# A change to a kernel

A Trainium2 kernel in raw Bass. Each change is traced through the code before it is run; then its result is given, and at the end why.

## The inputs

From the reference program:

~~~python
D_MODEL = 1024
BATCH = 1
SEQ = 256
DEPTH = 1
HEAD_DIM = 64
SB_HEADS = 8
SB_WIDTH = SB_HEADS * HEAD_DIM
RG_BLOCKS = 4
RG_BLOCK_DIM = 64
RG_WIDTH = RG_BLOCKS * RG_BLOCK_DIM
CA_HEADS = 4
CA_WIDTH = CA_HEADS * HEAD_DIM
D_MIX = SB_WIDTH + RG_WIDTH + CA_WIDTH
D_IN = 3 * SB_WIDTH + 2 * RG_WIDTH + CA_WIDTH
IN_SPLITS = (SB_WIDTH, 2 * SB_WIDTH, 3 * SB_WIDTH, 3 * SB_WIDTH + RG_WIDTH, 3 * SB_WIDTH + 2 * RG_WIDTH)
MEM_LEN = 256
CONV_WIDTH = 4
LRU_C = 8.0
SB_BLOCK = 128
N_EXPERTS = 64
TOP_K = 8
N_GROUPS = 8
TOPK_GROUPS = 4
D_EXPERT = 256
D_SHARED = 256
ROUTED_SCALE = 2.5
RMS_EPS = 1e-6
kernel_name = 'hybrid_stickbreak_rglru_memxattn_moe'
_drawn_inputs = setup_inputs
def setup_inputs(seed: int = 0) -> dict:
    key = jax.random.key(seed)
    ks = jax.random.split(key, 28)
    f = jnp.float32
    L = DEPTH
    def nrm(k, shape, fan_in):
        return jax.random.normal(k, shape, f) * fan_in ** -0.5
    def gain(k, shape):
        return 1.0 + 0.02 * jax.random.normal(k, shape, f)
    def small(k, shape):
        return 0.02 * jax.random.normal(k, shape, f)
    u = jax.random.uniform(ks[11], (L, RG_WIDTH), f, 0.9, 0.999)
    a0 = u ** (1.0 / LRU_C)
    lru_lambda = jnp.log(a0) - jnp.log1p(-a0)
    return {
        'x': jax.random.normal(ks[0], (BATCH, SEQ, D_MODEL), f),
        'mem': jax.random.normal(ks[1], (BATCH, MEM_LEN, D_MODEL), f),
        'norm_mix_g': gain(ks[2], (L, D_MODEL)),
        'norm_mem_g': gain(ks[3], (L, D_MODEL)),
        'w_in': nrm(ks[4], (L, D_MODEL, D_IN), D_MODEL),
        'conv_w': nrm(ks[5], (L, CONV_WIDTH, RG_WIDTH), CONV_WIDTH),
        'conv_b': small(ks[6], (L, RG_WIDTH)),
        'w_rgate': nrm(ks[7], (L, RG_BLOCKS, RG_BLOCK_DIM, RG_BLOCK_DIM), RG_BLOCK_DIM),
        'b_rgate': small(ks[8], (L, RG_WIDTH)),
        'w_igate': nrm(ks[9], (L, RG_BLOCKS, RG_BLOCK_DIM, RG_BLOCK_DIM), RG_BLOCK_DIM),
        'b_igate': small(ks[10], (L, RG_WIDTH)),
        'lru_lambda': lru_lambda,
        'w_mem_kv': nrm(ks[12], (L, D_MODEL, 2 * CA_WIDTH), D_MODEL),
        'q_norm_g': gain(ks[13], (L, HEAD_DIM)),
        'k_norm_g': gain(ks[14], (L, HEAD_DIM)),
        'g_out_sb': gain(ks[15], (L, SB_WIDTH)),
        'g_out_rg': gain(ks[16], (L, RG_WIDTH)),
        'g_out_ca': gain(ks[17], (L, CA_WIDTH)),
        'w_out': nrm(ks[18], (L, D_MIX, D_MODEL), D_MIX),
        'norm_ffn_g': gain(ks[19], (L, D_MODEL)),
        'w_router': nrm(ks[20], (L, D_MODEL, N_EXPERTS), D_MODEL),
        'router_bias': 0.01 * jax.random.normal(ks[21], (L, N_EXPERTS), f),
        'w_gate_e': nrm(ks[22], (L, N_EXPERTS, D_MODEL, D_EXPERT), D_MODEL),
        'w_up_e': nrm(ks[23], (L, N_EXPERTS, D_MODEL, D_EXPERT), D_MODEL),
        'w_down_e': nrm(ks[24], (L, N_EXPERTS, D_EXPERT, D_MODEL), D_EXPERT),
        'w_gate_sh': nrm(ks[25], (L, D_MODEL, D_SHARED), D_MODEL),
        'w_up_sh': nrm(ks[26], (L, D_MODEL, D_SHARED), D_MODEL),
        'w_down_sh': nrm(ks[27], (L, D_SHARED, D_MODEL), D_SHARED),
    }
def setup_inputs(seed=0):
    import zlib
    import numpy as np
    out = dict(_drawn_inputs(seed))
    spreads = {}
    factors = {'b_rgate': 3.591, 'b_igate': 2.779}
    for name, (base, spread) in spreads.items():
        noise = np.random.default_rng([zlib.crc32(name.encode()), seed]).standard_normal(out[name].shape)
        drawn = base * np.exp(spread * noise) if base else spread * noise
        out[name] = __import__('jax').numpy.asarray(drawn.astype(out[name].dtype))
    for name, factor in factors.items():
        out[name] = (out[name] * factor).astype(out[name].dtype)
    return out
~~~

## The kernel

This version passes the check below. Parts that the changes do not touch are left out, as marked.

~~~python
import concourse.bass as bass
from concourse import mybir
from contextlib import ExitStack
def hybrid_decoder_layer(
    nc: bass.Bass,
    x, x_t, mem, mem_t, vec_t, w_qk, w_v, w_rest, w_mem, wg_t, w_out, norm_ffn_g, w_router, router_bias,
    w_gate_e, w_up_e, w_down_e, w_gate_sh, w_up_sh, w_down_sh, out,
):
    F32, F32R, BF16, I32 = mybir.dt.float32, mybir.dt.float32r, mybir.dt.bfloat16, mybir.dt.int32
    ALU = mybir.AluOpType
    ACT = mybir.ActivationFunctionType
    AX = mybir.AxisListType
    P = 128
    _, SEQ, D = x.shape
    NT = SEQ // P
    KD = D // P
    HD = 64
    SB, RG, CA = 512, 256, 256
    SB_HEADS, CA_HEADS = SB // HD, CA // HD
    NE, GROUPS, DE = w_router.shape[2], 8, w_gate_e.shape[3]
# ... lines 21 to 23 left out
    FIXED, HALF, TABLE = 6, 30, 8
    STEPS, SHARED, RESIDUAL = KD // 2, 11, 14
    EPS = 1e-6
# ... lines 27 to 37 left out
    for i, kind in enumerate(kinds):
# ... lines 39 to 51 left out
    loads, freed_cells = [("gate", 0), ("up", 0)], []
    for g in groups:
        loads += [(part, e) for part in ("gate", "up", "down") for e in g.experts]
        freed_cells += [(part, e, g.index) for part in ("gate", "up") for e in g.experts]
        if g.index == 0:
            freed_cells += [("gate", 0, 0), ("up", 0, 0)]
        freed_cells += [("down", e, g.index) for e in g.experts]
# ... lines 59 to 65 stand in the diff
        cell_of[load] = cell_of[part, e]
        fill_of[load] = fill_of[part, e] + 1
        taken_from[load] = (part, e, at_group)
    fills_in_all = [max(fill_of[load] for load in loads if cell_of[load] == i) for i in range(CELLS)]
    KB = 1024
    base = (nc.sbuf_base + 31) // 32 * 32
    o_ring = base
    o_more = o_ring + 96 * KB
    o_A = o_more + 16 * KB
    o_R = o_A + 32 * KB
    o_V = o_R + 24 * KB
    o_O = o_V + 16 * KB
    def at(name, offset, shape, dt=F32):
        return nc.alloc_sbuf_tensor_at(name, shape, dt, offset=offset)
# ... lines 80 to 89 left out
    cell_at = [o_ring + 8 * KB * i for i in range(12)] + [o_A + 16 * KB, o_A + 24 * KB, o_R + 8 * KB, o_O + 8 * KB, o_more, o_more + 8 * KB]
    cell_gu = [at(f"cell_gu{i}", cell_at[i], [P, KD, DE]) for i in range(CELLS)]
    cell_d = [at(f"cell_d{i}", cell_at[i], [P, KH, D]) for i in range(CELLS)]
    s_gu = at("s_gu", cell_at[0], [P, 2, KD, DE])
    xT_in = at("xT_in", o_ring, [P, KD, SEQ])
    memT_in = at("memT_in", o_ring + 8 * KB, [P, KD, SEQ])
    x_in = at("x_in", o_ring + 56 * KB, [P, NT, D])
# ... lines 97 to 102 stand in the diff
    memT_lo = at("memT_lo", o_A + 24 * KB, [P, KD, SEQ], F32R)
    w_kv_lo = at("w_kv_lo", o_ring + 72 * KB, [P, KD, 2 * CA], F32R)
    w_kv = at("w_kv", o_ring + 72 * KB, [P, KD, 2 * CA])
    ca_raw = at("ca_raw", o_ring + 64 * KB, [P, 2, NT, CA])
# ... lines 107 to 117 stand in the diff
    rg_a = r("rg_a", [P, 2, SEQ])
    rg_t = r("rg_t", [P, 2, SEQ])
    rg_u = r("rg_u", [P, 2, SEQ])
    y_sq = at("y_sq", o_R + 16 * KB, [P, KD, SEQ])
    x1_sq = at("x1_sq", o_R + 8 * KB, [P, D])
# ... lines 123 to 129 left out
    NZ = 3 * P
    beta = [r(f"beta{b}", [P, NZ]) for b in range(2)]
    keep = [r(f"keep{b}", [P, NZ]) for b in range(2)]
    rest = [r(f"rest{b}", [P, NZ + 2]) for b in range(2)]
# ... lines 134 to 145 left out
    gate = r("gate", [P, 2, SEQ])
    qkca = r("qkca", [P, 4, SEQ])
# ... lines 148 to 153 stand in the diff
    g_ffn = at("g_ffn", o_O + 12 * KB + 2080 + 2 * KB, [P, D])
    rt = Space(o_O + 8 * KB)
# ... lines 156 to 193 left out
    caps = at("caps", r.offset + 4 * NE, [P, NE])
# ... lines 195 to 204 left out
    stat = r("stat", [P, 16])
# ... lines 206 to 209 left out
    ca_rs = r("ca_rs", [P, 2, NT, CA_HEADS])
    g_rs = r("g_rs", [P, 3, NT])
    grp = r("grp", [P, NT, 16])
    row = r("row", [P, 1])
# ... lines 214 to 216 left out
    before = r("before", [P, NE])
# ... lines 218 to 221 left out
    MIX, MEM, GOUT, CW, CB, BR, BI, LAM, QN, KN = 0, 8, 16, 24, 32, 34, 36, 38, 40, 41
    with ExitStack() as ctx:
        ps = ctx.enter_context(nc.psum_tensor("ps", [P, 8, 512], F32))
        U, T, Y, ACC = 0, 1, (2, 3), (4, 5, 6, 7)
        (
            xT_loaded, memT_loaded, x_loaded, mem_loaded, vec_loaded, wg_loaded, wV_loaded, kv_loaded, wo_loaded, x1_loaded,
            gffn_loaded, rt_loaded, rb_loaded, consts, zeroed, ssq_act, std_act, xn_dve, diag_dve, row_ps, row_act,
            xT_act, xT_dve, unit_ps, unit_act, unit_dve, conv_dve, z_ps,
            bc_act, mask_pool, w_dve, wT_ps, wT_act, o_ps, yT_dve, lam_act, lam_dve, gelu_dve, gelu_act,
            rg_act, camax_dve, cap_dve, oca_ps, oca_dve, yrg_dve, ysq_act, wo_ps, x1_dve, x2T_ps, x2T_act,
            x2T_dve, split_act, rt_ps, score_act, route_dve, count_ps, cnt_dve, s_gu_ps,
# ... lines 233 to 241 stand in the diff
            unit_ps unit_act unit_dve conv_dve z_ps bc_act mask_pool w_dve
            wT_ps wT_act o_ps yT_dve lam_act lam_dve gelu_dve gelu_act rg_act camax_dve cap_dve oca_ps
            oca_dve yrg_dve ysq_act wo_ps x1_dve x2T_ps x2T_act x2T_dve split_act rt_ps
            score_act route_dve count_ps cnt_dve s_gu_ps s_sg_act s_h_dve s_hT_ps s_hT_dve
# ... lines 246 to 262 stand in the diff
                walk.append(("z", i - 1))
            if 4 <= i <= 11:
# ... lines 265 to 272 stand in the diff
                       for g in gs for t in ts for half in range(2)]
        ACT_K, DVE_K = [0, 1, 4, 5], [2, 3, 6, 7]
        def freed(eng, n):
            count = owner[:n + 1].count(owner[n])
            eng.wait_ge(unit_act if owner[n] == "act" else unit_dve, count)
        def wait_loaded(eng, part, e):
            eng.wait_ge(cell_loaded[cell_of[part, e]], 16 * fill_of[part, e])
# ... lines 280 to 297 left out
        def load_cell(sp, part, e, src):
            i = cell_of[part, e]
            sp.dma_start((cell_d if part == "down" else cell_gu)[i][:], src).then_inc(cell_loaded[i], 16)
        def wait_cell(sp, part, e):
# ... lines 302 to 306 left out
            else:
                sp.wait_ge(y_ps if held == "down" else gu_ps, 2 * at_group + (1 if held == "gate" else 2))
        @block.sync
        def _(sp):
            sp.dma_start(xT_in[:], x_t).then_inc(xT_loaded, 16)
            for n in range(8):
                sp.dma_start(wA[n][:], w_qk[n]).then_inc(wA_loaded[n], 16)
# ... lines 314 to 318 left out
            for g in (2, 0, 1):
                if g == 0:
                    sp.dma_start(w_kv[:], w_mem).then_inc(kv_loaded, 16)
                sp.dma_start(wR[g][:], w_rest[g]).then_inc(wR_loaded[g], 16)
# ... lines 323 to 328 left out
            shared_of = {"gate": w_gate_sh, "up": w_up_sh, "down": w_down_sh}
            rows_of = {"gate": KD, "up": KD, "down": KH}
            def load_fixed(part, e):
                load_cell(sp, part, e, expert(experts_of[part], e - 1, rows_of[part]))
            def load_shared(part):
# ... lines 334 to 359 stand in the diff
            load_fixed("gate", 5)
            load_fixed("gate", 6)
            sp.wait_ge(ssq_act, 6)
            load_fixed("up", 5)
            sp.wait_ge(gates_dve, 1)
# ... lines 365 to 381 left out
            for e in groups[-1].experts:
                sp.dma_start(cell_d[cell_of["down", e]][:, :, 512:D], ranked(w_down_e, chosen[e - first], KH)[:, :, 512:D]).then_inc(tail_loaded, 16)
            def store(n):
                for half in range(2):
                    c = slice(half * 512, (half + 1) * 512)
                    for t, sem in ((0, out_act), (1, out_dve)):
                        sp.wait_ge(sem, 2 * n + half + 1)
                        sp.dma_start(out[0, t * P:(t + 1) * P, c], x1[:, t, c]).then_inc(stored, 16)
# ... lines 390 to 393 left out
            with nc.sync.If(n_more > 0):
                sp.wait_ge(y_ps, 2 * NG)
                with nc.sync.Fori(0, n_more) as i:
# ... lines 397 to 402 left out
                    sp.wait_ge(ov_y_ps, 2 * i + 1)
# ... lines 404 to 407 left out
        def _(pool):
            chain = [0]
            def link(ins):
                chain[0] += 1
                ins.then_inc(pool_chain, 1)
                pool.wait_ge(pool_chain, chain[0])
# ... lines 414 to 416 left out
            pool.memset(stat[:, 14:15], 0.0).then_inc(consts, 1)
# ... lines 418 to 424 left out
            link(pool.iota(row[:], pattern=[[0, 1]], base=0, channel_multiplier=1, allow_small_or_imprecise_dtypes=True))
            link(pool.memset(upper[:], 1.0))
            link(pool.affine_select(out=upper[:], in_=upper[:], compare_op=ALU.is_gt, fill=0.0, base=0,
                                    pattern=[[1, P]], channel_multiplier=-1))
# ... lines 429 to 445 stand in the diff
                        last = pool.affine_select(out=t[:, c * P:(c + 1) * P], in_=t[:, c * P:(c + 1) * P],
# ... lines 447 to 470 left out
            pool.tensor_tensor(y_sq[:, 0, :], y_sq[:, 0, :], y_sq[:, 1, :], ALU.add).then_inc(ysum_pool, 1)
            pool.wait_ge(unit_ps, 26)
            for k in (4, 6):
                pool.wait_ge(ysq_act, k + 2)
                pool.tensor_tensor(y_sq[:, k, :], y_sq[:, k, :], y_sq[:, k + 1, :], ALU.add).then_inc(ysum_pool, 1)
        @block.scalar
        def _(act):
            chain = [0]
            def link(ins):
                chain[0] += 1
                ins.then_inc(act_chain, 1)
                act.wait_ge(act_chain, chain[0])
            def squares(src, col, n0):
                for t in range(NT):
                    if n0 + t:
                        act.wait_ge(ssq_act, n0 + t)
                    nc.scalar.activation(ca_sq[:].rearrange("p a t c -> p (a t c)"), src[:, t, :], ACT.Square,
                                         accum_out=stat[:, col + t:col + t + 1]).then_inc(ssq_act, 1)
            def root(col, n):
                act.wait_ge(xn_dve, n)
                nc.scalar.activation(stat[:, col + 2:col + 4], stat[:, col + 2:col + 4], ACT.Sqrt).then_inc(std_act, 1)
            act.dma_start(vec[:], vec_t).then_inc(vec_loaded, 16)
            act.wait_ge(consts, 1)
            nc.scalar.activation(stat[:, 14:15], stat[:, 14:15], ACT.Sqrt).then_inc(act_chain, 1)
# ... lines 495 to 497 left out
            for k in ACT_K:
                nc.scalar.mul(hT[:, k, :], xT_in[:, k, :], vec[:, MIX + k:MIX + k + 1]).then_inc(xT_act, 1)
            def row():
                act.wait_ge(row_ps, 1)
                nc.scalar.copy(rstd_row[:], ps[:, 4, 0:SEQ]).then_inc(row_act, 1)
            def evac(n):
                act.wait_ge(unit_ps, n + 1)
# ... lines 505 to 512 stand in the diff
                    nc.scalar.mul(ca_raw[:, 1, n - 12, :], b[:, 0:CA], stat[:, n - 6:n - 5]).then_inc(unit_act, 1)
                else:
                    dst, bias = (rg_r, BR) if n == 20 else (rg_i, BI)
                    link(nc.scalar.activation(dst[:, 0, :], b[:, 0:SEQ], ACT.Sigmoid, bias=vec[:, bias:bias + 1]))
                    nc.scalar.activation(dst[:, 1, :], b[:, SEQ:2 * SEQ], ACT.Sigmoid,
                                         bias=vec[:, bias + 1:bias + 2]).then_inc(unit_act, 1)
# ... lines 519 to 523 left out
            def split_a(i):
                if i:
                    act.wait_ge(unit_ps, 8)
                    act.wait_ge(memT_loaded, 16)
                    for k in range(KD):
                        nc.scalar.mul(memT_hi[:, k, :], memT_in[:, k, :], vec[:, MEM + k:MEM + k + 1]).then_inc(ahi_act, 1)
                else:
                    act.wait_ge(xT_act, KD // 2)
                    act.wait_ge(xT_dve, KD // 2)
                    nc.scalar.copy(hT_hi[:], hT[:]).then_inc(ahi_act, 1)
            def split_w(i):
# ... lines 535 to 540 stand in the diff
            root(0, 1)
            def square_and_gain(k):
                nc.scalar.activation(y_sq[:, k, :], yT[:, k, :], ACT.Square).then_inc(ysq_act, 1)
                nc.scalar.mul(yT[:, k, :], yT[:, k, :], vec[:, GOUT + k:GOUT + k + 1]).then_inc(yg_act, 1)
            for kind, n in walk:
                if kind == "unit" and owner[n] == "act":
                    evac(n)
                elif kind == "split_a":
# ... lines 549 to 554 stand in the diff
                    root(4, 3)
                    act.wait_ge(lam_dve, 1)
                    nc.scalar.activation(lam[:, 1, :], lam[:, 0, :], ACT.Exp).then_inc(lam_act, 1)
                elif kind == "row":
                    row()
                elif kind == "z":
# ... lines 561 to 563 left out
                    zb = ps[:, 4 + n % 2, 0:NZ]
                    nc.scalar.activation(beta[n % 2][:], zb, ACT.Sigmoid, scale=SCALE).then_inc(bc_act, 1)
                    nc.scalar.activation(keep[n % 2][:], zb, ACT.Sigmoid, scale=-SCALE).then_inc(bc_act, 1)
                elif kind == "t":
# ... lines 568 to 574 stand in the diff
                    for k in range(3):
                        act.wait_ge(yT_dve, k + 1)
# ... lines 577 to 582 left out
            act.wait_ge(unit_act, owner[:22].count("act"))
# ... lines 584 to 587 left out
            for h in range(CA_HEADS):
                act.wait_ge(camax_dve, h + 1)
                if h >= 2:
                    act.wait_ge(unit_ps, 27 + h - 2 + 1)
                for t in range(NT):
# ... lines 593 to 597 left out
                    else:
                        ins.then_inc(unit_act, 1)
            act.wait_ge(rg_dve, 1)
# ... lines 601 to 682 left out
        def _(dve):
            chain = [0]
            def link(ins):
                chain[0] += 1
                ins.then_inc(dve_chain, 1)
                dve.wait_ge(dve_chain, chain[0])
# ... lines 689 to 692 left out
            def inverse(col, n_std):
                dve.wait_ge(std_act, n_std)
                nc.vector.reciprocal(stat[:, col + 2:col + 4], stat[:, col + 2:col + 4]).then_inc(xn_dve, 1)
            dve.wait_ge(vec_loaded, 16)
            dve.wait_ge(xT_loaded, 16)
            for k in DVE_K:
                nc.vector.tensor_scalar(hT[:, k, :], xT_in[:, k, :], vec[:, MIX + k:MIX + k + 1], None,
                                        ALU.mult).then_inc(xT_dve, 1)
            link(nc.vector.tensor_scalar(lam[:, 2, :], vec[:, LAM:LAM + 2], -1.0, None, ALU.mult))
            nc.vector.tensor_tensor(lam[:, 0, :], vec[:, LAM:LAM + 2], lam[:, 2, :], ALU.min).then_inc(lam_dve, 1)
            def log1p():
# ... lines 704 to 719 left out
            def evac(n):
                dve.wait_ge(unit_ps, n + 1)
                b = ps[:, n % 4, :]
                if n < 8 or 14 <= n < 18:
# ... lines 724 to 735 stand in the diff
                    link(nc.vector.tensor_scalar(v_ca[:, n - 12, :], b[:, CA:2 * CA], rms, None, ALU.mult))
                    dst, src = ca_raw[:, 1, n - 12, :], b[:, 0:CA]
                else:
                    j = n - 18
                    nc.vector.tensor_scalar(qkca[:, 2 * j:2 * j + 2, :], b.rearrange("p (c q) -> p c q", c=2),
                                            vec[:, QN + j:QN + j + 1], None, ALU.mult).then_inc(unit_dve, 1)
                    return
                nc.vector.tensor_scalar(dst, src, rms, None, ALU.mult).then_inc(unit_dve, 1)
            def split_a(i):
                if i:
                    for k in range(KD):
                        dve.wait_ge(ahi_act, 2 + k)
                        nc.vector.scalar_tensor_tensor(memT_lo[:, k, :], memT_in[:, k, :], vec[:, MEM + k:MEM + k + 1],
                                                       memT_hi[:, k, :].bitcast(F32), ALU.mult, ALU.subtract).then_inc(alo_dve, 1)
                else:
                    dve.wait_ge(ahi_act, 1)
                    nc.vector.tensor_tensor(hT_lo[:], hT[:], hT_hi[:].bitcast(F32), ALU.subtract).then_inc(alo_dve, 1)
            def split_w(i):
                dve.wait_ge(whi_act, i + 1)
                c = slice(i % 2 * 4, i % 2 * 4 + 4)
                nc.vector.tensor_tensor((wV_lo, w_kv_lo)[i // 2][:, c, :], (wV, w_kv)[i // 2][:, c, :],
                                        (wV_hi, w_kv_hi)[i // 2][:, c, :].bitcast(F32), ALU.subtract).then_inc(wlo_dve, 1)
            split_a(0)
# ... lines 759 to 762 left out
            for t in range(NT):
                nc.vector.tensor_scalar(rstd_diag[:, t, :], ident[:], stat[:, 2 + t:3 + t], None, ALU.mult).then_inc(diag_dve, 1)
            def conv():
# ... lines 766 to 778 left out
            def gelu_argument():
# ... lines 780 to 783 left out
                nc.vector.tensor_tensor(rg_g[:], rg_g[:], gate[:], ALU.mult).then_inc(gelu_dve, 1)
            for kind, n in walk:
# ... lines 786 to 794 left out
                elif kind == "z":
                    if n == 0:
                        dve.wait_ge(zeroed, 1)
# ... lines 798 to 800 left out
                    nc.vector.tensor_tensor_scan(rs[:, 0:P][:, ::-1], kp[:, 0:P][:, ::-1], zeros[:, 0:P], 1.0,
                                                 ALU.mult, ALU.add).then_inc(dve_chain, 1)
                    nc.vector.tensor_tensor_scan(rs[:, P + 1:NZ + 1][:, ::-1], kp[:, P:NZ][:, ::-1], zeros[:], 1.0,
                                                 ALU.mult, ALU.add).then_inc(dve_chain, 1)
                    chain[0] += 2
                    dve.wait_ge(dve_chain, chain[0])
# ... lines 807 to 818 left out
                elif kind == "log1p":
                    log1p()
                elif kind == "ca_square":
                    for u in range(10, 14):
                        freed(dve, u)
# ... lines 824 to 836 stand in the diff
                nc.vector.tensor_scalar(mx[:, :, h], mx[:, :, h], -SCALE, None, ALU.mult).then_inc(camax_dve, 1)
            def ca_norm(h):
                b = h % 2
                freed(dve, 22 + h)
                sums = stat[:, 8 + 2 * b:10 + 2 * b]
# ... lines 842 to 845 left out
            def ca_evac(h):
                dve.wait_ge(unit_ps, 28 + h)
                if h == 2:
                    dve.wait_ge(oca_ps, 1)
                if h == 3:
                    dve.wait_ge(unit_ps, 32)
                nc.vector.tensor_copy(ca_pT[h % 2][:], ps[:, (27 + h) % 4, :].rearrange("p (m q) -> p m q", m=2)).then_inc(unit_dve, 1)
            def ca_result(j):
                dve.wait_ge(unit_ps, 32 + j)
                nc.vector.tensor_copy(yT[:, 6 + j, :], ps[:, (31 + j) % 4, 0:SEQ]).then_inc(oca_dve, 1)
            def mean_square(g, width):
                dve.wait_ge(unit_ps, SUMS[g] + 1)
                nc.vector.tensor_scalar(g_rs[:, g, :], ps[:, SUMS[g] % 4, 0:NT], 1.0 / width, EPS, ALU.mult,
                                        ALU.add).then_inc(unit_dve, 1)
            def residual(u):
                g, t, half = projections[u]
                if t == 0 and half == 0:
                    dve.wait_ge(g_rt_act, g + 1)
# ... lines 864 to 904 left out
            def second_norm(t, meanwhile=()):
                dve.wait_ge(ssq_act, 5 + t)
                rms = stat[:, 2 + t:3 + t]
# ... lines 908 to 968 left out
            def build_pick(c):
                for column, v, width, n in pick_parts[c]:
                    for t in range(NT):
                        src = posm[:, t, v:v + n] if v < FIXED else posv[:, t, v - FIXED:v - FIXED + n]
# ... lines 973 to 1043 left out
            def extra_pair(i):
# ... lines 1045 to 1060 left out
                for half in range(2):
                    dve.wait_ge(ov_yhi_act, 2 * i + half + 1)
                    c = slice(half * 512, (half + 1) * 512)
                    nc.vector.scalar_tensor_tensor(ylo[:, c], ps[:, Y[half], :], ov_gslot[:], yhi[:, c].bitcast(F32),
                                                   ALU.mult, ALU.subtract).then_inc(ov_ylo_dve, 1)
            def group(g):
# ... lines 1067 to 1069 left out
                if g.index == TABLE:
                    dve.wait_ge(item_ps, 1)
                    nc.vector.tensor_copy(extra[:], ps[0:1, T, 0:2 * P]).then_inc(extra_dve, 1)
# ... lines 1073 to 1086 left out
                        shared_evac(t)
                    room_left()
# ... lines 1089 to 1095 stand in the diff
                    c = slice(half * 512, (half + 1) * 512)
# ... lines 1097 to 1103 stand in the diff
                c = slice(half * 512, (half + 1) * 512)
                nc.vector.tensor_copy(x1[:, 1, c], ps[:, ACC[2 + half], :]).then_inc(out_dve, 1)
            for g in groups:
                group(g)
            dve.wait_ge(residual_ps, 1)
            for half in range(2):
                result(half, 2 * half + 2)
            dve.wait_ge(extra_dve, 1)
            n_more = nc.vector.value_load(n_extra[0:1, 0:1], min_val=0, max_val=NE // 2)
            with nc.vector.If(n_more > 0):
                with nc.vector.Fori(0, n_more) as i:
                    extra_pair(i)
                dve.wait_ge(stored, 64)
# ... lines 1117 to 1119 left out
        def _(pe):
            mm = nc.tensor.matmul
            pe.wait_ge(consts, 2)
            for _ in range(WARM_UP):
                mm(ps[:, 0, 0:SEQ], ident[:], zeros[:], start=True, stop=True)
            def unit(n):
# ... lines 1126 to 1139 stand in the diff
                                pe.wait_ge(xT_act, ACT_K.index(k) + 1)
                            else:
                                pe.wait_ge(xT_dve, DVE_K.index(k) + 1)
# ... lines 1143 to 1152 stand in the diff
                        pe.wait_ge(alo_dve, 1 + KD * i)
                        for k in range(KD):
                            if k % 4 == 0:
                                pe.wait_ge(wlo_dve, 2 * i + k // 4 + 1)
                            for m, (a, w) in enumerate(((a_hi, w_hi), (a_lo, w_hi), (a_hi, w_lo))):
# ... lines 1158 to 1164 stand in the diff
                            last = nc.tensor.transpose(b[:, c:c + P], ca_raw[:, n - 18, t, m * P:(m + 1) * P], ident[:])
                elif n < 22:
# ... lines 1167 to 1180 left out
                elif n in SUMS:
                    g = SUMS.index(n)
                    pe.wait_ge(ysum_pool, g + 1)
# ... lines 1184 to 1192 left out
                last.then_inc(unit_ps, 1)
# ... lines 1194 to 1307 left out
            def shared_down(t, half):
                pe.wait_ge(s_hT_dve, t + 1)
                for kk in range(KH):
                    last = mm(ps[:, ACC[2 * t + half], :], s_hT[:, kk, t * P:(t + 1) * P],
                              cell_d[cell_of["down", 0]][:, kk, half * 512:(half + 1) * 512], start=False, stop=False,
                              skip_group_check=True)
# ... lines 1314 to 1381 left out
            def down(cells, sem, halves=range(2)):
# ... lines 1383 to 1404 left out
            def extra_pair(i):
# ... lines 1406 to 1426 left out
                pe.wait_ge(ov_h_dve, i + 1)
# ... lines 1428 to 1430 left out
                pe.wait_ge(ov_hTs_dve, i + 1)
                down((2, 5), ov_y_ps)
                pe.wait_ge(ov_yhi_act, 2 * i + 2)
                pe.wait_ge(ov_ylo_dve, 2 * i + 2)
                pe.wait_ge(ov_S_act, i + 1)
                scatter(S[0], last_ps)
            def group(g):
                buf, c0 = pick[g.chunk % 2], g.column
                source = xg[g.chunk % 2]
                if g.index == TABLE:
                    pe.wait_ge(item_dve, 1)
# ... lines 1442 to 1445 left out
                    last.then_inc(item_ps, 1)
# ... lines 1447 to 1450 left out
                if g.index == 1:
# ... lines 1452 to 1458 stand in the diff
                    slots_T(lambda t: buf[:, t, c0:c0 + P], lambda t: gate_of(t).rearrange("p n two -> p (n two)"), g.n, pt_ps)
                for part in ("gate", "up"):
                    for e in g.experts:
                        wait_loaded(pe, part, e)
                    gate_or_up(lambda k, c: source[:, k, c0 + c.start:c0 + c.stop], part, [cell_of[part, e] for e in g.experts],
# ... lines 1464 to 1485 left out
                if g.index == 0:
                    pe.wait_ge(gates_dve, 1)
# ... lines 1488 to 1578 left out
~~~

## The check

Each version is built for the chip and then run in the instruction-level simulator with its race detector on. The run must end, and the outputs must be finite and agree with the reference within bounds. A version can fail by a data race, a semaphore race, a deadlock, NaN or inf, wrong values, a read of memory that it has not written, or a refusal by the build. The simulator fills memory that was never written with NaN and refuses most reads of bytes that still belong to an earlier tile. The race detector takes semaphore waits and drains, with what follows from them, as order. Queue order serves between TensorE's matmuls and transposes, except in the row-tile case below; on another engine it does not order a compute instruction's write after an earlier compute instruction's read, whatever the distance. It also counts as data races, when nothing orders them, two engines on one PSUM bank and 32-partition quadrant, reads included; two matmuls from different row tiles of one tiling mode into one bank and quadrant; and two Pool instructions in which different Q7 cores both read or both write the same 16 partitions, the cores being counted from each operand's start partition. A wait on an engine's compute instruction covers its earlier compute instructions. Most reads of SBUF or PSUM bytes last written under another tensor's name are refused, padding included.

## Change 1, to the kernel above

~~~diff
--- before.py
+++ after.py
@@ -59,7 +59,7 @@
         if g.index == SHARED:
             loads.append(("down", 0))
             freed_cells.append(("down", 0, g.index))
-    cell_of = dict(zip(loads, [0, 1, 16, 4, 17, 5, 3, 2, 6, 9, 7, 10, 8, 11, 12, 13, 14, 15]))
+    cell_of = dict(zip(loads, [0, 1, 6, 4, 7, 5, 3, 2, 16, 9, 17, 10, 8, 11, 12, 13, 14, 15]))
     fill_of = {load: 1 for load in cell_of}
     taken_from = {}
     for load, (part, e, at_group) in zip(loads[CELLS:], freed_cells):
@@ -97,6 +97,7 @@
     hT = at("hT", o_ring + 48 * KB, [P, KD, SEQ])
     hT_hi = at("hT_hi", o_ring + 16 * KB, [P, KD, SEQ], F32R)
     hT_lo = at("hT_lo", o_ring + 24 * KB, [P, KD, SEQ], F32R)
+    h_both = at("h_both", o_ring + 16 * KB, [P, 2, KD, SEQ], F32R)
     wV_hi = at("wV_hi", o_ring + 32 * KB, [P, KD, 512], F32R)
     w_kv_hi = at("w_kv_hi", o_A, [P, KD, 512], F32R)
     memT_hi = at("memT_hi", o_A + 16 * KB, [P, KD, SEQ], F32R)
@@ -107,11 +108,16 @@
     ca_sq = at("ca_sq", o_ring + 68 * KB, [P, 2, NT, CA])
     mem_in = at("mem_in", o_ring + 88 * KB, [P, NT, D])
     wA = [at(f"wA{n}", o_A + 4 * KB * n, [P, KD, P]) for n in range(8)]
+    wA_lo = [at(f"wA_lo{n}", o_A + 4 * KB * n, [P, KD, P], F32R) for n in range(8)]
+    wA_hi = [at(f"wA_hi{b}", o_more + 4 * KB * b, [P, KD, P], F32R) for b in range(4)]
+    w2_both = at("w2_both", o_more, [P, 2, KD, CA], F32R)
     wo = at("wo", o_A, [P, KD, D])
     xg = [at(f"xg{b}", o_A + 8 * KB * b, [P, KD, 2 * P]) for b in range(2)]
     s_sg = at("s_sg", o_V + 4 * KB, [P, NT, DE])
     s_h = at("s_h", o_V + 6 * KB, [P, NT, KH, P])
     wR = [at(f"wR{g}", o_R + 8 * KB * g, [P, KD, 256]) for g in range(3)]
+    wR_lo = [at(f"wR_lo{g}", o_R + 8 * KB * g, [P, KD, 256], F32R) for g in range(2)]
+    wR_hi = [at(f"wR_hi{g}", o_more + 8 * KB * g, [P, KD, 256], F32R) for g in range(2)]
     r = Space(o_R)
     rg_r = r("rg_r", [P, 2, SEQ])
     rg_i = r("rg_i", [P, 2, SEQ])
@@ -148,6 +154,7 @@
     v_ca = r("v_ca", [P, NT, CA])
     rstd_diag = at("rstd_diag", r.offset + 6 * KB, [P, NT, P])
     rstd_row = at("rstd_row", r.offset + 7 * KB, [P, SEQ])
+    both = at("both", r.offset + 5 * KB, [P, SEQ])
     yT = r("yT", [P, KD, SEQ])
     x1 = at("x1", o_O, [P, NT, D])
     ov_xg = at("ov_xg", o_O + 8 * KB, [P, KD, P])
@@ -233,9 +240,9 @@
             s_sg_act, s_h_dve, s_hT_ps, s_hT_dve, pick_dve, order_pool, perm_dve, perm_ps, ids_dve, gateT_ps, gateT_act, gatev_ps, split_dve, gather_ps, xg_act, xg_dve, gu_ps,
             sg_act, h_dve, hT_ps, hTs_dve, pt_ps, S_act, gslot_dve, y_ps, s_down_ps, yhi_act, ylo_dve,
             ov_pick_dve, ov_gather_ps, ov_xg_act, ov_xg_dve, ov_pt_ps, ov_S_act, ov_gslot_dve, ov_gu_ps,
-            ov_sg_act, ov_h_dve, ov_hT_ps, ov_hTs_dve, ov_y_ps, ov_yhi_act, ov_ylo_dve, item_dve, room_dve, caps_dve,
-            item_ps, extra_dve, last_ps, out_act, out_dve, stored, tail_loaded, residual_ps, act_chain, dve_chain, pool_chain, rg_dve, ca_ss_dve, ca_rt_act,
-            ca_rs_dve, gates_dve, ahi_act, alo_dve, whi_act, wlo_dve, yg_act, ysum_pool, g_rt_act,
+            ov_sg_act, ov_h_dve, ov_hT_ps, ov_hTs_dve, ov_y_ps, ov_yhi_act, ov_ylo_dve, item_dve, room_dve,
+            item_ps, extra_dve, last_ps, out_act, out_dve, stored, tail_loaded, residual_ps, act_chain, dve_chain, pool_chain, rg_dve, ca_dve, ca_rt_act,
+            gates_dve, win_hi_act, win_lo_pool, ahi_act, alo_dve, whi_act, wlo_dve, yg_act, ysum_pool, g_rt_act,
         ) = [ctx.enter_context(nc.semaphore(name)) for name in """
             xT_loaded memT_loaded x_loaded mem_loaded vec_loaded wg_loaded wV_loaded kv_loaded wo_loaded x1_loaded gffn_loaded
             rt_loaded rb_loaded consts zeroed ssq_act std_act xn_dve diag_dve row_ps row_act xT_act xT_dve
@@ -246,17 +253,18 @@
             pick_dve order_pool perm_dve perm_ps ids_dve gateT_ps gateT_act gatev_ps split_dve gather_ps xg_act xg_dve gu_ps sg_act h_dve hT_ps hTs_dve pt_ps S_act gslot_dve y_ps s_down_ps
             yhi_act ylo_dve ov_pick_dve ov_gather_ps ov_xg_act ov_xg_dve ov_pt_ps ov_S_act
             ov_gslot_dve ov_gu_ps ov_sg_act ov_h_dve ov_hT_ps ov_hTs_dve ov_y_ps ov_yhi_act ov_ylo_dve
-            item_dve room_dve caps_dve item_ps extra_dve last_ps out_act out_dve stored tail_loaded residual_ps act_chain dve_chain pool_chain rg_dve ca_ss_dve
-            ca_rt_act ca_rs_dve gates_dve ahi_act alo_dve whi_act wlo_dve yg_act ysum_pool g_rt_act
+            item_dve room_dve item_ps extra_dve last_ps out_act out_dve stored tail_loaded residual_ps act_chain dve_chain pool_chain rg_dve ca_dve
+            ca_rt_act gates_dve win_hi_act win_lo_pool ahi_act alo_dve whi_act wlo_dve yg_act ysum_pool g_rt_act
         """.split()]
         wA_loaded = [ctx.enter_context(nc.semaphore(f"wA_loaded{n}")) for n in range(8)]
         wR_loaded = [ctx.enter_context(nc.semaphore(f"wR_loaded{g}")) for g in range(3)]
         cell_loaded = [ctx.enter_context(nc.semaphore(f"cell_loaded{i}")) for i in range(CELLS)]
         block = ctx.enter_context(nc.Block())
-        owner = ["dve"] * 8 + ["act", "dve"] * 3 + ["dve"] * 4
+        owner = ["dve"] * 8 + ["act"] + ["dve"] * 3 + ["act"] + ["dve"] * 5
         owner += ["dve", "dve", "act", "act"] + ["act"] * 4 + ["dve"] * 5 + [None, None] + ["dve"] * 2
-        walk = [("unit", 0), ("unit", 1), ("row", 0), ("unit", 2), ("unit", 3), ("unit", 4), ("split_w", 0), ("unit", 5),
-                ("split_w", 1), ("unit", 6), ("mem_norm", 0), ("unit", 7), ("split_a", 1)]
+        walk = [("unit", 0), ("unit", 1), ("split_q", 2), ("row", 0), ("split_q", 3), ("unit", 2), ("split_q", 4), ("unit", 3),
+                ("split_q", 5), ("split_q", 6), ("unit", 4), ("split_w", 0), ("split_q", 7), ("unit", 5), ("split_w", 1), ("unit", 6),
+                ("mem_norm", 0), ("unit", 7), ("split_r", 2), ("split_a", 1)]
         for i in range(1, 15):
             walk.append(("unit", 7 + i))
             if i <= 8:
@@ -265,8 +273,9 @@
                 walk.append(("av", i - 4))
             if 3 <= i <= 10:
                 walk.append(("t", i - 3))
-            walk += {2: [("split_w", 2)], 3: [("split_w", 3)], 5: [("log1p", 0)], 7: [("ca_square", 0)], 8: [("ca_norm", 0)], 9: [("conv", 0)],
+            walk += {2: [("split_w", 2)], 3: [("split_w", 3)], 5: [("split_r", 0), ("log1p", 0)], 6: [("split_r", 1)], 7: [("ca_square", 0)], 8: [("ca_norm", 0)], 9: [("conv", 0)],
                      11: [("gelu", 0)]}.get(i, [])
+        IN_PARTS = list(range(2, 8)) + list(range(14, 18))
         rg_cols = {14: (0, 0), 15: (0, P), 16: (1, 0), 17: (1, P)}
         SUMS = (26, 33, 34)
         projections = [(g, t, half) for gs, ts in (((0,), (0, 1)), ((1, 2), (0,)), ((1, 2), (1,)))
@@ -334,26 +343,33 @@
                 i, src = cell_of[part, 0], shared_of[part][0].rearrange("(p k) n -> p k n", k=rows_of[part])
                 dst = cell_d[i][:] if part == "down" else s_gu[:, i]
                 sp.dma_start(dst, src).then_inc(cell_loaded[i], 16)
+            sp.wait_ge(unit_ps, 2)
+            sp.wait_ge(alo_dve, 1)
             load_fixed("gate", 1)
+            sp.wait_ge(ssq_act, 2)
             load_fixed("up", 1)
             sp.wait_ge(unit_ps, 10)
-            load_fixed("down", 1)
             load_fixed("gate", 2)
             load_fixed("up", 2)
             sp.wait_ge(unit_ps, 14)
             sp.dma_start(wo[:], w_out).then_inc(wo_loaded, 16)
+            load_fixed("gate", 4)
+            load_fixed("up", 4)
             sp.wait_ge(z_ps, SB_HEADS)
             sp.dma_start(x1[:], x[0].rearrange("(t p) d -> p t d", p=P)).then_inc(x1_loaded, 16)
+            sp.wait_ge(unit_ps, 18)
+            load_fixed("down", 1)
+            load_fixed("down", 2)
+            load_fixed("gate", 3)
+            load_fixed("up", 3)
             sp.wait_ge(o_ps, SB_HEADS)
             sp.dma_start(w_rt[:], w_router[0].rearrange("(p k) e -> p k e", k=KD)).then_inc(rt_loaded, 16)
             sp.dma_start(rbias[:], router_bias[0].partition_broadcast(P)).then_inc(rb_loaded, 16)
             load_shared("gate")
             load_shared("up")
-            load_fixed("down", 2)
             sp.wait_ge(unit_ps, 20)
-            for e in (3, 4):
-                for part in ("gate", "up", "down"):
-                    load_fixed(part, e)
+            load_fixed("down", 3)
+            load_fixed("down", 4)
             sp.wait_ge(unit_ps, 26)
             sp.dma_start(g_ffn[:], norm_ffn_g[0].partition_broadcast(P)).then_inc(gffn_loaded, 16)
             sp.wait_ge(wo_ps, len(projections))
@@ -429,17 +445,32 @@
             link(pool.iota(iota1[:], pattern=[[1, SEQ + SLOTS]], base=1, channel_multiplier=0,
                            allow_small_or_imprecise_dtypes=True))
             pool.memset(grp[:], HUGE).then_inc(consts, 1)
-            pool.wait_ge(xT_act, KD // 2)
-            pool.wait_ge(xT_dve, KD // 2)
-            pool.wait_ge(alo_dve, 1 + KD)
-            for b in range(2):
-                link(pool.memset(rest[b][:, P:P + 1], 1.0))
-                last = pool.memset(rest[b][:, NZ + 1:NZ + 2], 1.0)
-                link(last)
-            pool.memset(stat[:, 15:16], 0.0).then_inc(zeroed, 1)
+            def edges():
+                pool.wait_ge(xT_act, KD // 2)
+                pool.wait_ge(xT_dve, KD // 2)
+                pool.wait_ge(alo_dve, 1 + KD)
+                for b in range(2):
+                    link(pool.memset(rest[b][:, P:P + 1], 1.0))
+                    last = pool.memset(rest[b][:, NZ + 1:NZ + 2], 1.0)
+                    link(last)
+                pool.memset(stat[:, 15:16], 0.0).then_inc(zeroed, 1)
+            def split_q(n):
+                pool.wait_ge(win_hi_act, n - 1)
+                pool.tensor_tensor(wA_lo[n][:], wA[n][:], wA_hi[n % 4][:].bitcast(F32), ALU.subtract).then_inc(win_lo_pool, 1)
+            def split_r(g):
+                pool.wait_ge(win_hi_act, (8, 9, 7)[g])
+                for c in (slice(0, 4), slice(4, 8)):
+                    hi, lo = (w2_both[:, 0, c, :], w2_both[:, 1, c, :]) if g == 2 else (wR_hi[g][:, c, :], wR_lo[g][:, c, :])
+                    pool.tensor_tensor(lo, wR[g][:, c, :], hi.bitcast(F32), ALU.subtract).then_inc(win_lo_pool, 1)
             for kind, h in walk:
+                if kind == "split_q":
+                    split_q(h)
+                elif kind == "split_r":
+                    split_r(h)
                 if kind != "z":
                     continue
+                if h == 0:
+                    edges()
                 pool.wait_ge(bc_act, 2 * h + 2)
                 for t, off in ((keep[h % 2], 1.0), (beta[h % 2], 0.0)):
                     for c in (0, 2):
@@ -505,8 +536,6 @@
                 b = ps[:, n % 4, :]
                 if n < 10:
                     nc.scalar.mul(v_sb[:, n - 8, :], b, stat[:, n - 6:n - 5]).then_inc(unit_act, 1)
-                elif n < 12:
-                    nc.scalar.mul(ca_raw[:, 0, n - 10, :], b[:, 0:CA], stat[:, n - 8:n - 7]).then_inc(unit_act, 1)
                 elif n < 14:
                     act.wait_ge(xn_dve, 4)
                     link(nc.scalar.mul(v_ca[:, n - 12, :], b[:, CA:2 * CA], stat[:, n - 6:n - 5]))
@@ -535,6 +564,15 @@
                 act.wait_ge((wV_loaded, kv_loaded)[i // 2], 16)
                 c = slice(i % 2 * 4, i % 2 * 4 + 4)
                 nc.scalar.copy((wV_hi, w_kv_hi)[i // 2][:, c, :], (wV, w_kv)[i // 2][:, c, :]).then_inc(whi_act, 1)
+            def split_q(n):
+                act.wait_ge(wA_loaded[n], 16)
+                if n >= 6:
+                    act.wait_ge(unit_ps, n - 3)
+                nc.scalar.copy(wA_hi[n % 4][:], wA[n][:]).then_inc(win_hi_act, 1)
+            def split_r(g):
+                act.wait_ge(wR_loaded[g], 16)
+                act.wait_ge(unit_ps, 8 if g == 2 else 12)
+                nc.scalar.copy(w2_both[:, 0] if g == 2 else wR_hi[g][:], wR[g][:]).then_inc(win_hi_act, 1)
             split_a(0)
             act.wait_ge(x_loaded, 16)
             squares(x_in, 0, 0)
@@ -549,6 +587,10 @@
                     split_a(n)
                 elif kind == "split_w":
                     split_w(n)
+                elif kind == "split_q":
+                    split_q(n)
+                elif kind == "split_r":
+                    split_r(n)
                 elif kind == "mem_norm":
                     act.wait_ge(mem_loaded, 16)
                     squares(mem_in, 4, 2)
@@ -568,7 +610,7 @@
                     act.wait_ge(wT_ps, n + 1)
                     nc.scalar.copy(wT[n % 2][:], ps[:, 6, 0:NZ]).then_inc(wT_act, 1)
                 elif kind == "ca_norm":
-                    act.wait_ge(ca_ss_dve, 1)
+                    act.wait_ge(ca_dve, 1)
                     nc.scalar.activation(ca_rs[:], ca_rs[:], ACT.Sqrt).then_inc(ca_rt_act, 1)
                 elif kind == "gelu":
                     act.wait_ge(unit_ps, 18)
@@ -724,12 +766,17 @@
                     if n == 0:
                         dve.wait_ge(row_act, 1)
                     dst = qk[:, n, :] if n < 8 else xpad[:, n - 14, 3:3 + SEQ] if n < 16 else gate[:, n - 16, :]
-                    nc.vector.tensor_tensor(dst, b[:, 0:SEQ], rstd_row[:], ALU.mult).then_inc(unit_dve, 1)
+                    src = b[:, 0:SEQ]
+                    if n in IN_PARTS:
+                        src = both[:]
+                        link(nc.vector.reduce_sum(src, b.rearrange("p (i s) -> p s i", i=2), AX.X))
+                    nc.vector.tensor_tensor(dst, src, rstd_row[:], ALU.mult).then_inc(unit_dve, 1)
                     return
                 if n < 10:
                     dst, src, rms = v_sb[:, n - 8, :], b, stat[:, n - 6:n - 5]
                 elif n < 12:
-                    dst, src, rms = ca_raw[:, 0, n - 10, :], b[:, 0:CA], stat[:, n - 8:n - 7]
+                    dst, src, rms = ca_raw[:, 0, n - 10, :], both[:], stat[:, n - 8:n - 7]
+                    link(nc.vector.reduce_sum(src, b.rearrange("p (i s) -> p s i", i=2), AX.X))
                 elif n < 14:
                     dve.wait_ge(xn_dve, 4)
                     rms = stat[:, n - 6:n - 5]
@@ -824,13 +871,13 @@
                     link(nc.vector.tensor_tensor(ca_sq[:], ca_raw[:], ca_raw[:], ALU.mult))
                     link(nc.vector.reduce_sum(ca_rs[:].rearrange("p a t h -> p (a t h)"),
                                               ca_sq[:].rearrange("p a t (h d) -> p (a t h) d", d=HD), AX.X))
-                    nc.vector.tensor_scalar(ca_rs[:], ca_rs[:], 1.0 / HD, EPS, ALU.mult, ALU.add).then_inc(ca_ss_dve, 1)
+                    nc.vector.tensor_scalar(ca_rs[:], ca_rs[:], 1.0 / HD, EPS, ALU.mult, ALU.add).then_inc(ca_dve, 1)
                 elif kind == "ca_norm":
                     dve.wait_ge(ca_rt_act, 1)
                     link(nc.vector.reciprocal(ca_rs[:], ca_rs[:]))
                     heads = ca_raw[:].rearrange("p a t (h d) -> p (a t h) d", d=HD)
                     nc.vector.tensor_tensor(heads, heads, ca_rs[:].rearrange("p a t h -> p (a t h)").unsqueeze(2)
-                                            .to_broadcast([P, 2 * NT * CA_HEADS, HD]), ALU.mult).then_inc(ca_rs_dve, 1)
+                                            .to_broadcast([P, 2 * NT * CA_HEADS, HD]), ALU.mult).then_inc(ca_dve, 1)
             def ca_max(h):
                 dve.wait_ge(unit_ps, 23 + h)
                 link(nc.vector.reduce_max(mx[:, :, h], ps[:, (22 + h) % 4, :].rearrange("p (t m) -> p t m", t=NT), AX.X))
@@ -1089,7 +1136,7 @@
                 if g.index == 1:
                     dve.wait_ge(gatev_ps, 1)
                     split_gates(gatesv, ps[:, U, 0:NT * NV].rearrange("p (t v) -> p t v", t=NT).unsqueeze(3))
-                    nc.vector.tensor_copy(caps[:], ps[:, U, 2 * P:2 * P + NE]).then_inc(caps_dve, 1)
+                    nc.vector.tensor_copy(caps[:], ps[:, U, 2 * P:2 * P + NE]).then_inc(room_dve, 1)
                 dve.wait_ge(gslot_dve, gates_summed(g))
                 for half in range(2):
                     dve.wait_ge(yhi_act, 2 * g.index + half + 1)
@@ -1097,7 +1144,7 @@
                     nc.vector.scalar_tensor_tensor(ylo[:, c], ps[:, Y[half], :], gslot[:, g.index % 2:g.index % 2 + 1],
                                                    yhi[:, c].bitcast(F32), ALU.mult, ALU.subtract).then_inc(ylo_dve, 1)
                 if g.index == 1:
-                    dve.wait_ge(caps_dve, 1)
+                    dve.wait_ge(room_dve, 2)
                     list_extra()
             def result(half, n_last):
                 dve.wait_ge(last_ps, n_last)
@@ -1126,14 +1173,24 @@
                 if n >= 4:
                     freed(pe, n - 4)
                 b = ps[:, n % 4, :]
-                if n < 8 or 14 <= n < 18:
+                if n in IN_PARTS:
                     if n < 8:
-                        pe.wait_ge(wA_loaded[n], 16)
-                        w, c = wA[n], 0
+                        if n == 2:
+                            pe.wait_ge(alo_dve, 1)
+                        pe.wait_ge(win_hi_act, n - 1)
+                        pe.wait_ge(win_lo_pool, n - 1)
+                        hi, lo, c = wA_hi[n % 4], wA_lo[n], 0
                     else:
                         g, c = rg_cols[n]
-                        pe.wait_ge(wR_loaded[g], 16)
-                        w = wR[g]
+                        pe.wait_ge(win_lo_pool, 10 + 2 * g)
+                        hi, lo = wR_hi[g], wR_lo[g]
+                    for k in range(KD):
+                        mm(b, hi[:, k, c:c + P], h_both[:, :, k, :], start=k == 0, stop=k == KD - 1, skip_group_check=True)
+                        last = mm(b[:, 0:SEQ], lo[:, k, c:c + P], hT_hi[:, k, :], start=False, stop=k == KD - 1,
+                                  skip_group_check=True)
+                elif n < 2:
+                    pe.wait_ge(wA_loaded[n], 16)
+                    w, c = wA[n], 0
                     for k in range(KD):
                         if n == 0:
                             if k in ACT_K:
@@ -1143,10 +1200,12 @@
                         last = mm(b[:, 0:SEQ], w[:, k, c:c + P], hT[:, k, :], start=k == 0, stop=k == KD - 1)
                 elif n < 14:
                     if n in (10, 11):
-                        pe.wait_ge(wR_loaded[2], 16)
+                        pe.wait_ge(win_lo_pool, 8)
                         c = (n - 10) * P
                         for k in range(KD):
-                            last = mm(b[:, 0:CA], hT[:, k, c:c + P], wR[2][:, k, :], start=k == 0, stop=k == KD - 1)
+                            mm(b, hT_hi[:, k, c:c + P], w2_both[:, :, k, :], start=k == 0, stop=k == KD - 1, skip_group_check=True)
+                            last = mm(b[:, 0:CA], hT_lo[:, k, c:c + P], w2_both[:, 0, k, :], start=False, stop=k == KD - 1,
+                                      skip_group_check=True)
                     else:
                         i, c = (0, (n - 8) * P) if n < 10 else (1, (n - 12) * P)
                         a_hi, a_lo, w_hi, w_lo = ((hT_hi, hT_lo, wV_hi, wV_lo), (memT_hi, memT_lo, w_kv_hi, w_kv_lo))[i]
@@ -1158,7 +1217,7 @@
                                 last = mm(b, a[:, k, c:c + P], w[:, k, :], start=k == 0 and m == 0,
                                           stop=k == KD - 1 and m == 2)
                 elif n < 20:
-                    pe.wait_ge(ca_rs_dve, 1)
+                    pe.wait_ge(ca_dve, 2)
                     for m in range(2):
                         for t in range(NT):
                             c = m * SEQ + t * P
@@ -1452,7 +1511,7 @@
                     pe.wait_ge(gateT_act, 1)
                 if g.index == 2:
                     pe.wait_ge(gates_dve, 2)
-                    pe.wait_ge(caps_dve, 1)
+                    pe.wait_ge(room_dve, 2)
                 def picked_slots():
                     v = g.v
                     gate_of = (lambda t: gates2[:, t, v:v + g.n, :]) if v < FIXED else (lambda t: gatesv[:, t, v - FIXED:v - FIXED + g.n, :])
~~~

### Trace

1. The diff, hunk by hunk.
- `cell_of`: cells 16/6 and 17/7 trade places. With `loads` beginning gate0, up0 and one expert per group (group lines are left out; the swap and the `load_fixed` order fit this): gate1→6, up1→4, down1→7, gate2→5, up2→3, down2→2, gate3→16, up3→9, down3→17, gate4→10, up4→8, down4→11.
- New aliases: `h_both` over `hT_hi`+`hT_lo` (ring 16–32 KiB); `wA_lo`, `wR_lo` over `wA`, `wR`; `wA_hi`, `wR_hi`, `w2_both` in `o_more`; `both` inside `yT`.
- Semaphores: `ca_dve` merges two, `room_dve` absorbs `caps_dve`, `win_hi_act` and `win_lo_pool` are new.
- `owner`, `walk`, `IN_PARTS` change.
- Sync queue: loads reordered, new waits.
- Pool: `edges`, `split_q`, `split_r`. ScalarE: `split_q`, `split_r`, evac of 10/11 removed.
- VectorE: `reduce_sum` into `both`.
- TensorE: hi/lo matmuls for units 2–7, 10, 11, 14–17.

2. Semaphore counts. ScalarE increments `win_hi_act` in walk order: split_q 2..7 give 1..6, split_r 2 gives 7, split_r 0 gives 8, split_r 1 gives 9. Pool waits `n - 1` (n=2→1, n=7→6) and `(8, 9, 7)[g]`; these match. `win_lo_pool`: split_q gives 1..6, split_r 2 gives 7–8, split_r 0 gives 9–10, split_r 1 gives 11–12. TensorE waits 8 for units 10/11 and `10 + 2 * g` = 10, 12. All agree.

3. Merged semaphores. `ca_dve` reaches 1 after ca_square. ScalarE waits 1, and the second increment follows `dve.wait_ge(ca_rt_act, 1)`, so it is ordered behind that wait. TensorE waits 2, the full count. `room_dve` at 2 needs `room_left()` to have incremented once earlier, and its body is left out. Semaphore total: three removed, three added.

4. Can the walk deadlock? ScalarE split_q 6 waits `unit_ps` 3; unit 2 needs `win_lo_pool` 1 and `alo_dve` 1, both available earlier. split_q 7 waits 4 (unit 3, needs split_q 3). split_r 2 waits 8; unit 7 needs `freed(pe, 3)` and split_q 7, both earlier in the walk. split_r 0 waits 12; unit 11 needs `win_lo_pool` 8, and Pool's split_r 2 precedes `edges()`. Unit 14 comes at i=7, after split_r 0 (i=5); unit 16 after split_r 1 (i=6). No cycle appears.

5. Reuse of `o_more`. `wA_hi[2]` is rewritten by split_q 6 after `unit_ps` 3. Unit 2 waited `win_lo_pool` 1, so Pool's read is covered too. `w2_both[:, 0]` (0–8 KiB) is written after `unit_ps` 8; Pool writes `w2_both[:, 1]` (8–16 KiB) after `win_hi_act` 7, which follows the same wait. `wR_hi` waits 12, behind units 10/11. Cells 16 and 17 load after `unit_ps` 18 and 20, past the last reader, unit 17. These close.

6. Sync loads by byte. Cell 6 (ring 48–56 KiB) is `hT`. Its readers are now units 0/1, ScalarE's `hT_hi` copy and VectorE's `hT_lo` subtract; `unit_ps` 2 and `alo_dve` 1 cover them, the latter through `ahi_act` 1. No printed line touches cell 4 (32–40 KiB) before `wV_hi` except this load. `wV_hi` sits at `o_ring + 32 * KB` with 16 KiB, which is cells 4 and 5, and it is read until unit 9. up1 is loaded after only `ssq_act` 2, so up1→4 would collide.

7. Correction of the mapping in step 1. The passing code loaded gate1 and up1 with no wait, so both sat in the free `o_more` cells 16 and 17; indices 2 and 4 of `loads` are gate1 and up1, meaning two experts per group. Then gate1→6, gate2→4, up1→7, up2→5, down1→3, down2→2, gate3→16, gate4→9, up3→17, up4→10, down3→8, down4→11. Cell 7 is `x_in`, read by the two squares: `ssq_act` 2 closes it. Cells 4/5 (`wV_hi`) load after `unit_ps` 10. Cells 9/10 (`w_kv`, 72–88 KiB) load after 14. Cells 2/3 (`hT_hi`, `hT_lo`) and 16/17 load after 18. Cells 8 and 11 load after 20. The schedule is consistent.

8. `both`. `r.offset` is the start of `yT`; `both` takes 5–6 KiB, which is `yT[:, 5, :]`, below `rstd_diag` at 6 KiB. VectorE writes it with `link`, then reads it. The next `reduce_sum` (unit 3) overwrites `both` after unit 2's `tensor_tensor` read, which increments `unit_dve` with no link. Is the write-after-read ordered? Unit 3's evac waits only `unit_ps` 4, and TensorE's unit 3 does not call `freed` (n<4) nor wait on `unit_dve`. Between them the walk holds split_q 4, which VectorE does not handle in the printed lines. The check says queue order does not order a write after an earlier read here. On the printed lines this is an unordered pair, met at unit 3's evac; VectorE's walk dispatch is left out. Whether the writer of `yT[:, 5]` follows unit 17 is also left out.

9. `h_both`. Who writes these bytes under that name? `split_a(0)` is unchanged: `nc.scalar.copy(hT_hi[:], hT[:])` and `tensor_tensor(hT_lo[:], ...)`. No printed line, and no line of the diff, writes `h_both`. Unit 2, k=0, issues `mm(b, hi[:, 0, 0:P], h_both[:, :, 0, :], ...)`, reading ring bytes 16–17 KiB and 24–25 KiB, last written as `hT_hi` and `hT_lo`. The check refuses most reads of bytes last written under another tensor's name. The passing aliases differ: `w_kv_lo` is written under its own name before TensorE reads it. `s_gu` is written by name in `load_shared` and covers `cell_gu[0]`/`[1]`; under which name it is read is left out. `w2_both` is written under its own name by ScalarE and Pool, and `wA_lo`, `wR_lo` likewise. `h_both` alone is read without a write, on every schedule, at unit 2's first matmul.

10. Operand legality. The moving operands are 2×256 = 512 columns, one bank. Pool's subtracts touch SBUF only, all from partition 0, writing F32R in place over `wA`/`wR`; the Trainium skill does not say whether GpSimd may write float32r, so a build refusal is possible but not shown. Consecutive Pool subtracts use disjoint column ranges with every core on its own partitions. Accumulation: `start=k == 0` covers all 512 columns, and the second matmul adds onto 0:256 with bits set; the sum is hi·hi + lo·hi + hi·lo, correct. The reduce reads one PSUM input.

11. `owner`: units 8 and 12 go to ScalarE, and 9, 10, 11, 13 to VectorE; the length stays 18. ScalarE's removed branch for 10/11 held no wait.

12. Weighing. Counts, cell loads and waits close. Two faults remain. The read of `h_both` at unit 2's first matmul comes on every schedule and precedes any write of `both`, since that needs `unit_ps` 3. The unordered rewrite of `both` at unit 3's evac comes later and could be closed by an unseen line. The forecast is a refused read of bytes held under `hT_hi`/`hT_lo`, with a data race on `both` second and a build refusal third.

Verdict before the run: it reads memory that it has not written, or goes out of bounds (chance of passing: 7 in 100).

### Result

The version read memory that it had not written, or went out of bounds.

~~~text
RuntimeError: Attempt to read data for sbuf tensor h_both_92 (id: 49) accessed memory that's potentially conflicting with
  - hT_hi_90 (line 79, 
~~~

## Trying a fix

Step 9 found this: h_both_92 (id 49) is the name read, hT_hi_90 the name that wrote; the list is cut after "line 79,". Making hT_hi and hT_lo views of h_both cures it. Step 8's rewrite of both gets a wait on earlier unit_dve increments.

~~~diff
--- before.py
+++ after.py
@@ -96,7 +96,6 @@
     x_in = at("x_in", o_ring + 56 * KB, [P, NT, D])
     hT = at("hT", o_ring + 48 * KB, [P, KD, SEQ])
-    hT_hi = at("hT_hi", o_ring + 16 * KB, [P, KD, SEQ], F32R)
-    hT_lo = at("hT_lo", o_ring + 24 * KB, [P, KD, SEQ], F32R)
     h_both = at("h_both", o_ring + 16 * KB, [P, 2, KD, SEQ], F32R)
+    hT_hi, hT_lo = h_both[:, 0], h_both[:, 1]
     wV_hi = at("wV_hi", o_ring + 32 * KB, [P, KD, 512], F32R)
     w_kv_hi = at("w_kv_hi", o_A, [P, KD, 512], F32R)
@@ -560,5 +559,5 @@
                     act.wait_ge(xT_act, KD // 2)
                     act.wait_ge(xT_dve, KD // 2)
-                    nc.scalar.copy(hT_hi[:], hT[:]).then_inc(ahi_act, 1)
+                    nc.scalar.copy(hT_hi, hT[:]).then_inc(ahi_act, 1)
             def split_w(i):
                 act.wait_ge((wV_loaded, kv_loaded)[i // 2], 16)
@@ -770,4 +769,5 @@
                     if n in IN_PARTS:
                         src = both[:]
+                        dve.wait_ge(unit_dve, owner[:n].count("dve"))
                         link(nc.vector.reduce_sum(src, b.rearrange("p (i s) -> p s i", i=2), AX.X))
                     nc.vector.tensor_tensor(dst, src, rstd_row[:], ALU.mult).then_inc(unit_dve, 1)
@@ -777,4 +777,5 @@
                 elif n < 12:
                     dst, src, rms = ca_raw[:, 0, n - 10, :], both[:], stat[:, n - 8:n - 7]
+                    dve.wait_ge(unit_dve, owner[:n].count("dve"))
                     link(nc.vector.reduce_sum(src, b.rearrange("p (i s) -> p s i", i=2), AX.X))
                 elif n < 14:
@@ -797,5 +798,5 @@
                 else:
                     dve.wait_ge(ahi_act, 1)
-                    nc.vector.tensor_tensor(hT_lo[:], hT[:], hT_hi[:].bitcast(F32), ALU.subtract).then_inc(alo_dve, 1)
+                    nc.vector.tensor_tensor(hT_lo, hT[:], hT_hi.bitcast(F32), ALU.subtract).then_inc(alo_dve, 1)
             def split_w(i):
                 dve.wait_ge(whi_act, i + 1)
~~~

Both halves are now written and read under h_both at the same bytes, with no new space. The added waits ask for 2 at unit 2, 9 at unit 10 and 12 at unit 14, all issued earlier by VectorE, so they cannot deadlock. Left-out uses of hT_hi, the unseen writer of yT[:, 5] or a race in the new splits could still fail the run, but a pass is the likelier end. Chance of passing: 77 in 100.

The patched version passed the check.

The run confirms that writing through views of `h_both` ends the refused read, though no run on a chip was made. Addresses and old waits stay the same, so this half only quiets the check. The two `unit_dve` waits close the reuse of `both` that step 8 raised, but were not tested alone. At unit 2 the wait is needless for `both`, which no printed line has read by then, and at units 10 and 14 it also covers a VectorE unit that does not use `both`. By the check's rule that a wait on an engine's compute instruction covers its earlier compute instructions, two buffers used in turn would serve too, since the `link` wait of the unit between covers the earlier read.

## Why change 1 failed

The deciding rule comes from the check's description, and the message bears it out: most reads of bytes last written under another tensor's name are refused. The earlier kernel had no `h_both` and read these bytes only under their written names.

By the code, only the checker objects to the naming: the layouts coincide, and `pe.wait_ge(alo_dve, 1)` orders unit 2's read after both writes, the first through `ahi_act`.

The trace in hindsight. Step 9 decided it. Step 1's cell mapping was a guess about left-out group lines and was false in most entries ("up1→4", "up3→9"), though gate1→6, down2→2, gate3→16 and down4→11 hold; step 7 gave up1→7, gate2→4, up3→17, gate4→9. Step 6's "up1→4 would collide" rested on the same guess and is false of this code: up1 goes to cell 7, which `ssq_act` 2 covers. Step 5's "after `unit_ps` 18 and 20" for cells 16 and 17 rested on that mapping: by step 7 both load after 18, which is still past unit 17. Step 10's "in place over `wA`/`wR`" misses `split_r(2)`, whose result goes to `w2_both[:, 1]`.

Step 8's write-after-read on `both` rested partly on left-out lines, and the failing run stopped before it could show. The patched version orders it with waits, so no run shows whether it would have been reported, and the race stays unconfirmed. The failing version got past the build to a refused read, which settles step 10's doubt: the build accepts these Pool subtracts writing float32r. The pass answers step 3's doubt about `room_dve` reaching 2, since the patch does not touch it.

To carry over. When a change adds a second name over bytes of SBUF, check for each read that its bytes were last written under the name that it uses. Moving the writers to views of the new name is one way, and reading under the written names is another. The check refuses most reads of bytes last written under another name even when addresses and waits are right.
